# A change to a kernel

A Trainium2 kernel in raw Bass. Each change is traced through the code before it is run; then its result is given, and at the end why.

## The inputs

From the reference program:

~~~python
D_MODEL = 1024
BATCH = 1
SEQ = 256
DEPTH = 2
N_MIXERS = 2
N_A = (DEPTH + 1) // 2
N_B = DEPTH // 2
LRU_WIDTH = D_MODEL
N_LRU_BLOCKS = 4
LRU_BLOCK = LRU_WIDTH // N_LRU_BLOCKS
CONV_WIDTH = 4
LRU_C = 8.0
A_MIN = 0.9
A_MAX = 0.999
HEAD_DIM = 64
N_HEADS = D_MODEL // HEAD_DIM
Q_BLOCK = 128
D_FF = int(math.ceil(8 * D_MODEL / 3 / 256)) * 256
RMS_EPS = 1e-6
DEPTH_2 = 1
MOBA_HEADS = 8
MOBA_HEAD_DIM = 64
MOBA_BLOCK = 256
MOBA_TOPK = 3
MOBA_Q_CHUNK = 64
DIFF_HEADS = 4
DIFF_HEAD_DIM = 64
ATTN_Q_BLOCK = 128
ROPE_THETA = 10000.0
N_GROUPS = 4
EXPERTS_PER_GROUP = 8
N_EXPERTS = N_GROUPS * EXPERTS_PER_GROUP
EXPERT_TOPK = 2
D_EXPERT = 512
NORM_EPS = 1e-6
NEG_INF = -1e30
MOBA_WIDTH = MOBA_HEADS * MOBA_HEAD_DIM
DIFF_QK_WIDTH = DIFF_HEADS * 2 * DIFF_HEAD_DIM
DIFF_V_WIDTH = DIFF_HEADS * 2 * DIFF_HEAD_DIM
_SEGMENTS = (MOBA_WIDTH, MOBA_WIDTH, MOBA_WIDTH, DIFF_QK_WIDTH, DIFF_QK_WIDTH, DIFF_V_WIDTH, D_MODEL, D_MODEL)
IN_WIDTH = sum(_SEGMENTS)
def setup_inputs(seed=0):
    out = dict(first_inputs(seed))
    for name, value in second_inputs(seed + 1).items():
        if name != "x":
            out[name + "_2"] = value
    return out
def setup_inputs(seed=0):
    import zlib
    import numpy as np
    out = dict(_drawn_inputs(seed))
    spreads = {}
    factors = {'lru_gate_b': 8.0,
     'b_ada_2': 3.224,
     'norm1_g_2': 8.0,
     'lambda_q1_2': 8.0,
     'lambda_k1_2': 8.0,
     'lambda_k2_2': 8.0,
     'diff_subln_g_2': 8.0,
     'norm2_g_2': 5.242,
     'b_group_2': 7.684,
     'b_expert_2': 8.0,
     'final_g_2': 2.949}
    for name, (base, spread) in spreads.items():
        noise = np.random.default_rng([zlib.crc32(name.encode()), seed]).standard_normal(out[name].shape)
        drawn = base * np.exp(spread * noise) if base else spread * noise
        out[name] = jnp.asarray(drawn.astype(out[name].dtype))
    for name, factor in factors.items():
        out[name] = (out[name] * factor).astype(out[name].dtype)
    return out
~~~

## The kernel

This version passes the check below. Parts that the changes do not touch are left out, as marked.

~~~python
from contextlib import ExitStack
import numpy as np
import concourse.bass as bass
from concourse import mybir
F32 = mybir.dt.float32
F32R = mybir.dt.float32r
I32 = mybir.dt.int32
ALU = mybir.AluOpType
ACT = mybir.ActivationFunctionType
AX_X = mybir.AxisListType.X
P = 128
SEQ = 256
D = 1024
KC = D // P
TC = SEQ // P
# ... lines 16 to 19 left out
HD = 64
N_EXP, N_GRP, GRP = 32, 4, 8
D_EXP = 512
EC = D_EXP // P
SLOTS = 2 * SEQ
SC = SLOTS // P
WIN = 64
SLOT_PAD = SLOTS + WIN
EPS = 1e-6
SCALE = HD ** -0.5
NEG = -1e30
LAM_INIT = 0.2
# ... lines 32 to 38 stand in the diff
         + [f"ffn0_{i}" for i in range(FFN_STEPS)]
         + ["q0", "q1", "k0", "k1", "v0", "v1", "wo0", "wo1"]
         + [f"ffn1_{i}" for i in range(FFN_STEPS)]
         + ["qm", "km", "vm", "qd", "kd", "vd", "gm0", "gm1", "gd0", "gd1", "pm", "pd", "out0", "out1"])
UNIT = 4096
# ... lines 44 to 47 left out
EXPERT_SLOTS = 3
# ... lines 49 to 65 left out
FIRST_PLACE = {"rec0": 2, "q0": 1}
def ring_places():
    places, at, previous = [], 0, None
    for name in UNITS:
        size = FFN_UNIT if name.startswith("ffn") else UNIT
        if name in FIRST_PLACE:
            at = FIRST_PLACE[name] * UNIT
        elif size != previous or at + size > RING_A:
            at = 0
        places.append((at, size))
        at, previous = at + size, size
    before = []
    for n, (a, s) in enumerate(places):
# ... lines 79 to 85 stand in the diff
            return ctx.enter_context(nc.sbuf_tensor(name, shape, dt))
        def sem(name):
            return ctx.enter_context(nc.semaphore(name))
        with nc.sbuf_tensor("parts", [P, 3 * MATRIX], F32R) as parts:
            pass
        wbuf = sb("wbuf", [P, EXPERT_SLOTS * EXPERT])
        ring_b = wbuf[:, 4 * MATRIX:6 * MATRIX]
        ring_a = wbuf[:, 6 * MATRIX:9 * MATRIX]
        xT = sb("xT", [P, KC, SEQ])
# ... lines 95 to 97 left out
        cst = sb("cst", [P, N_CONST])
        cols = sb("cols", [P, N_ROWS_A + N_ROWS_B])
        rstd = sb("rstd", [P, SEQ])
        ada = sb("ada", [P, 48])
        gain = sb("gain", [P, 2, KC])
        small = sb("small", [P, 400])
        bias36 = sb("bias36", [P, N_GRP + N_EXP])
        info = sb("info", [1, 3 * N_EXP], I32)
        ps = ctx.enter_context(nc.psum_tensor("ps", [P, 8, 512], F32))
        ident = cst[:, C_ID:C_ID + P]
        after = cst[:, C_AFTER:C_AFTER + P]
        before = cst[:, C_BEFORE:C_BEFORE + P]
        ones = cst[:, C_ONES:C_ONES + P]
        rot = cst[:, C_ROT:C_ROT + P]
# ... lines 112 to 117 stand in the diff
            return flat(lo, k * SEQ).rearrange("p (k t) -> p k t", k=k)
        hT = fm(0)
        WORK = 2048
        rec = flat(WORK, KC * (SEQ + 3)).rearrange("p (k t) -> p k t", k=KC)
# ... lines 122 to 125 left out
        xtok = flat(WORK + 2080 + 4096, 2048).rearrange("p (c f) -> p c f", c=TC)
        rows_a = flat(WORK, P)
        rows_b = flat(WORK + P, P)
# ... lines 129 to 140 left out
        vd = flat(WORK + 5120, 1024).rearrange("p (c f) -> p c f", c=TC)
        gm = fm(WORK + 6144)
        TMP = WORK + 8192
        rope = flat(TMP, 512)
        rope_t = flat(TMP + 512, 512)
        rope_u = flat(TMP + 1024, 512)
        ada_acc = flat(WORK + 6144, 1024).rearrange("p (b n) -> p b n", b=2)
        pbuf = [flat(TMP + 384 * i, 384) for i in range(2)]
        ptb = [flat(TMP + 768 + 384 * i, 384) for i in range(2)]
        h2tok = flat(2048, 2048).rearrange("p (c f) -> p c f", c=TC)
        pick = flat(4096, 1024).rearrange("p (c s) -> p c s", c=TC)
# ... lines 152 to 165 stand in the diff
            i = row + (N_ROWS_A if table else 0)
            return cols[:, i:i + 1]
        a_loaded = [sem(f"a_loaded{i}") for i in range(3)]
        fi_loaded = [sem(f"fi_loaded{i}") for i in range(2)]
        fo_loaded = [sem(f"fo_loaded{i}") for i in range(2)]
        unit_summed = sem("unit_summed")
        ada_loaded = [sem(f"ada_loaded{i}") for i in range(2)]
        ada_used = sem("ada_used")
        ada_psum = sem("ada_psum")
        gates_in = sem("gates_in")
        const_in, rows_in, xtok_in, rope_in, route_in = (sem(n) for n in ("const_in", "rows_in", "xtok_in", "rope_in", "route_in"))
        ident_in = sem("ident_in")
        slotno_in = sem("slotno_in")
        lam_in = sem("lam_in")
        tile_done = sem("tile_done")
        evac = [sem(f"evac{b}") for b in range(4)]
        setup_pe, setup_ev = sem("setup_pe"), sem("setup_ev")
        x_ready = sem("x_ready")
        sq_done, sum_done, ms_done, root_done = (sem(n) for n in ("sq_done", "sum_done", "ms_done", "root_done"))
        h_part, h_ready = sem("h_part"), sem("h_ready")
        dve_ch, act_ch = sem("dve_ch"), sem("act_ch")
        pad_zero = sem("pad_zero")
        sp8_ready = sem("sp8_ready")
        conv_done, gate_sum, ta_done, ratio_done, mult_done, y_done = (
            sem(n) for n in ("conv_done", "gate_sum", "ta_done", "ratio_done", "mult_done", "y_done"))
        ffn_g, ffn_gu, ffn_silu, ffn_hid, ffn_hid_hi, ffn_hid_lo = (
            sem(n) for n in ("ffn_g", "ffn_gu", "ffn_silu", "ffn_hid", "ffn_hid_hi", "ffn_hid_lo"))
        fh_hi, fh_lo, fg_hi, fg_lo, fu_hi, fu_lo, fd_hi, fd_lo = (
            sem(n) for n in ("fh_hi", "fh_lo", "fg_hi", "fg_lo", "fu_hi", "fu_lo", "fd_hi", "fd_lo"))
        z_done, soft_done, spm_done, z_read, suf_done, arg_done, w_exp, w_done, o_done, o_evac = (
            sem(n) for n in ("z_done", "soft_done", "spm_done", "z_read", "suf_done", "arg_done", "w_exp", "w_done", "o_done", "o_evac"))
        mod_ready = sem("mod_ready")
        roped = sem("roped")
        s_done, s_max, p_exp, p_norm, t_done, pt_evac, av_done, av_evac = (
            sem(n) for n in ("s_done", "s_max", "p_exp", "p_norm", "t_done", "pt_evac", "av_done", "av_evac"))
        osq_done, osum_done, oms_done, oroot_done, on_ready = (
            sem(n) for n in ("osq_done", "osum_done", "oms_done", "oroot_done", "on_ready"))
# ... lines 203 to 220 stand in the diff
            if name == "gates":
                return v.rearrange("p (g n c d) -> p g n c d", g=2, n=4, c=2)
            if name[:2] in ("lo", "wo", "pm", "pd") or name[:3] == "out":
                return v.rearrange("p (k f) -> p k f", k=4)
# ... lines 225 to 283 left out
        def window(start, w):
            at = nc.s_assert_within(start + w * WIN, 0, SLOTS, skip_runtime_bounds_check_because="w * WIN is less than the expert's slots, which end by SLOTS, or w is 0")
            return bass.ds(at, WIN)
        def start_of(eng, e):
            return eng.value_load(info[0:1, bass.ds(e, 1)], min_val=0, max_val=SLOTS)
        def more_windows(eng, e):
            return (eng.value_load(info[0:1, bass.ds(e + N_EXP, 1)], min_val=0, max_val=SEQ // WIN - 1),
                    eng.value_load(info[0:1, bass.ds(e + 2 * N_EXP, 1)], min_val=0, max_val=SLOTS // WIN))
        def load_gate_up(eng, s, e):
            for m, w in enumerate(("w_gate_2", "w_up_2")):
                eng.dma_start(gu_place[s][:, m], a[w][0, bass.ds(e, 1)].rearrange("e (p k) f -> p (e k) f", k=KC)).then_inc(gu_loaded[s], 16)
        def load_down(eng, s, e):
            eng.dma_start(d_place[s], a["w_down_2"][0, bass.ds(e, 1)].rearrange("e (k p) f -> p (e k) f", p=P)).then_inc(d_loaded[s], 16)
        block = ctx.enter_context(nc.Block())
        @block.sync
        def _(sp):
            sp.dma_start(ident, a["constants"][:, C_ID:C_ID + P]).then_inc(ident_in, 16)
            sp.dma_start(xtok, a["x"][0].rearrange("(c p) f -> p c f", p=P)).then_inc(xtok_in, 16)
            def load_unit(name):
                n = UNIT_NO[name]
                if unit_before[n]:
                    wait_used(sp, unit_before[n])
# ... lines 306 to 313 left out
                sp.dma_start(dst, unit_source(name)).then_inc(a_loaded[s], 16)
            def load_ffn(layer, i, slot, free=None):
                g, u, dn = ffn_views(slot)
                if free is not None:
                    sp.wait_ge(fu_lo, free)
                w_in, w_out = a["ffn_w_in"][layer], a["ffn_w_out"][layer]
                sp.dma_start(g, w_in[:, bass.ds(i * FFN_COLS, FFN_COLS)].rearrange("(k p) n -> p k n", p=P)).then_inc(fi_loaded[slot], 16)
                sp.dma_start(u, w_in[:, bass.ds(i * FFN_COLS + D_FF, FFN_COLS)].rearrange("(k p) n -> p k n", p=P)).then_inc(fi_loaded[slot], 16)
                if free is not None:
                    sp.wait_ge(fd_lo, free)
                sp.dma_start(dn, w_out[bass.ds(i * FFN_COLS, FFN_COLS), :].rearrange("(k p) n -> p k n", p=P)).then_inc(fo_loaded[slot], 16)
            def load_ffn_layer(layer):
                for i in range(2):
                    wait_used(sp, unit_before[UNIT_NO[f"ffn{layer}_{i}"]])
# ... lines 328 to 333 left out
            for name in UNITS:
# ... lines 335 to 339 left out
                if name == "vm":
                    load_gate_up(sp, 0, 0)
                    load_down(sp, 0, 0)
                if name == "vd":
                    load_gate_up(sp, 1, 1)
                    load_down(sp, 1, 1)
                if name == "kd":
                    sp.wait_ge(h_ready, 4 * KC)
                    sp.dma_start(rope, a["rope"]).then_inc(rope_in, 16)
# ... lines 349 to 381 stand in the diff
            pool.dma_start(bias36[:, 0:N_GRP], a["b_group_2"].to_broadcast([P, N_GRP])).then_inc(lam_in, 16)
            pool.dma_start(bias36[:, N_GRP:], a["b_expert_2"].to_broadcast([P, N_EXP])).then_inc(lam_in, 16)
            for i, n in enumerate(("lambda_q1_2", "lambda_k1_2", "lambda_q2_2", "lambda_k2_2")):
                pool.dma_start(small[:, i * HD:(i + 1) * HD], a[n].to_broadcast([P, HD])).then_inc(lam_in, 16)
# ... lines 386 to 391 left out
                pool.wait_ge(w_exp, h + 1)
                nc.gpsimd.tensor_tensor(sk_e[h % 3], sk_e[h % 3], stick, ALU.mult).then_inc(w_done, 1)
            pool.wait_ge(x_ready, 4 * 7)
            pool.dma_start(w_route[:, :, 0:N_GRP], a["w_group_2"][0].rearrange("(k p) n -> p k n", p=P)).then_inc(route_in, 16)
# ... lines 396 to 402 stand in the diff
                n_more, before_more = more_windows(pool, e)
                pool.wait_ge(gu_done[0], e + 1)
# ... lines 405 to 416 stand in the diff
            def link(ins):
                n_chain[0] += 1
                ins.then_inc(act_ch, 1)
                act.wait_ge(act_ch, n_chain[0])
            def norm_square(n):
                for b in range(4):
                    act.wait_ge(x_ready, 4 * n + b + 1)
                    nc.scalar.activation(hT[:, 2 * b:2 * b + 2], xT[:, 2 * b:2 * b + 2], ACT.Square).then_inc(sq_done, 1)
            def norm_root(n):
                act.wait_ge(ms_done, n + 1)
                nc.scalar.activation(rstd[:], rstd[:], ACT.Sqrt).then_inc(root_done, 1)
            def norm_shift(n, shift):
                for k in range(KC):
                    act.wait_ge(h_part, KC * (n - 3) + k + 1)
                    nc.scalar.activation(hT[:, k], hT[:, k], ACT.Identity, bias=ada[:, shift + k:shift + k + 1]).then_inc(h_ready, 1)
# ... lines 432 to 455 left out
            nc.scalar.activation(small[:, 256:264], cols[:, N_ROWS_A + R_C:N_ROWS_A + R_C + 8], ACT.Silu).then_inc(mod_ready, 1)
            link(nc.scalar.activation(small[:, 272:280], lam, ACT.Abs))
            link(nc.scalar.activation(small[:, 272:280], small[:, 272:280], ACT.Exp, scale=-1.0))
            nc.scalar.activation(small[:, 272:280], small[:, 272:280], ACT.Ln, bias=1.0).then_inc(sp8_ready, 1)
# ... lines 460 to 493 left out
            for hf in range(2):
                act.wait_ge(ratio_done, hf + 1)
                half = tb[:, HALF * hf:HALF * hf + HALF]
                nc.scalar.activation(half, half, ACT.Sqrt, scale=2.0).then_inc(mult_done, 1)
            def split_g(slot, loads):
                act.wait_ge(fi_loaded[slot], 32 * loads)
                nc.scalar.activation(fg_part[0], ffn_views(slot)[0], ACT.Copy).then_inc(fg_hi, 1)
            def split_u(slot):
                nc.scalar.activation(fu_part[0], ffn_views(slot)[1], ACT.Copy).then_inc(fu_hi, 1)
            def ffn_norm(n, layer):
# ... lines 504 to 507 left out
                for k in range(KC):
                    act.wait_ge(h_part, KC * layer + k + 1)
                    nc.scalar.activation(h_part_of[0][:, k], hT[:, k], ACT.Copy).then_inc(fh_hi, 1)
            def ffn(layer):
                base = layer * FFN_STEPS
                summed = summed_by(f"ffn{layer}_0")
                def step(s, n, loads, next_loads, before=True):
# ... lines 515 to 518 left out
                    nc.scalar.activation(hid[:, s], ps[:, 2 * s, :], ACT.Silu).then_inc(ffn_silu, 1)
                    if next_loads is not None:
                        split_u(1 - s)
                    act.wait_ge(fo_loaded[s], 16 * loads)
                    if before:
                        act.wait_ge(unit_summed, n - base + summed - 1)
                    nc.scalar.activation(fd_part[0], ffn_views(s)[2], ACT.Copy).then_inc(fd_hi, 1)
# ... lines 526 to 540 left out
            def soft(h):
# ... lines 542 to 547 left out
                nc.scalar.activation(sk_e[b], sk_e[b], ACT.Ln, bias=1.0).then_inc(soft_done, 1)
# ... lines 549 to 551 left out
            def o_copy(c):
                act.wait_ge(o_done, 2 * c + 2)
                nc.scalar.activation(hT[:, c], ps[:, 4 + c % 2, 0:256], ACT.Copy).then_inc(o_evac, 1)
# ... lines 555 to 590 left out
            def pt_copy(u):
# ... lines 592 to 594 left out
                nc.scalar.activation(ptb[u % 2], ps[:, 6, 0:384], ACT.Copy).then_inc(pt_evac, 1)
            def av_copy(u):
                act.wait_ge(av_done, u + 1)
                dst = qm[:, u // 2] if u < 8 else qd[:, u - 8]
                nc.scalar.activation(dst, ps[:, 7, 0:256], ACT.Copy).then_inc(av_evac, 1)
# ... lines 600 to 619 left out
            nc.scalar.activation(fm(0, 4), fm(0, 4), ACT.Sqrt).then_inc(oroot_done, 1)
            norm_square(6)
            norm_root(6)
            norm_shift(6, 24)
            for c in range(TC):
                act.wait_ge(gmax_done, 1)
                ins = nc.scalar.activation(small[:, 100 + 4 * c:104 + 4 * c], small[:, 36 * c:36 * c + 4], ACT.Exp,
                                           bias=small[:, 96 + c:97 + c], accum_out=small[:, 110 + c:111 + c])
            ins.then_inc(gexp_done, 1)
            act.wait_ge(m2_ready, 1)
            nc.scalar.activation(small[:, 114:116], small[:, 112:114], ACT.Exp).then_inc(e2_done, 1)
            for q in range(4):
                act.wait_ge(htok_pe, q + 1)
                nc.scalar.activation(h2tok[:, q // 2, (q % 2) * 512:(q % 2 + 1) * 512], ps[:, q, :], ACT.Copy).then_inc(htok_ev, 1)
# ... lines 634 to 663 stand in the diff
            def link(ins):
                n_chain[0] += 1
                ins.then_inc(dve_ch, 1)
                dve.wait_ge(dve_ch, n_chain[0])
            def norm_scale(n, gains, done=h_part, after=lambda k: None):
                dst = xT if done is x_ready else hT
                dve.wait_ge(sum_done, n + 1)
                nc.vector.tensor_scalar(rstd[:], ps[:, SUM_BANK[n], 0:SEQ], 1.0 / D, EPS, ALU.mult, ALU.add).then_inc(ms_done, 1)
                dve.wait_ge(root_done, n + 1)
                link(nc.vector.reciprocal(rstd[:], rstd[:]))
                for k in range(KC):
                    ins = nc.vector.scalar_tensor_tensor(out=dst[:, k], in0=xT[:, k], scalar=gains(k), in1=rstd[:], op0=ALU.mult, op1=ALU.mult)
                    if done is not x_ready or k % 2 == 1:
                        ins.then_inc(done, 1)
                    after(k)
# ... lines 679 to 732 left out
            def subtract(lo, whole, hi, hi_sem, count, done):
                dve.wait_ge(hi_sem, count)
                nc.vector.tensor_tensor(lo, whole, hi.bitcast(F32), ALU.subtract).then_inc(done, 1)
# ... lines 736 to 742 left out
            def ffn_norm(n, layer, gains):
# ... lines 744 to 747 left out
                nc.vector.nop().then_inc(h_ready, KC)
# ... lines 749 to 800 left out
            nc.vector.scalar_tensor_tensor(out=gain[:, 1], in0=ada[:, 32:40], scalar=1.0, in1=cols[:, N_ROWS_A + R_N2:N_ROWS_A + R_N2 + 8],
                                           op0=ALU.add, op1=ALU.mult).then_inc(mod_ready, 1)
# ... lines 803 to 897 left out
            nc.vector.nop().then_inc(oms_done, 1)
# ... lines 899 to 908 left out
            for i in range(4):
# ... lines 910 to 915 left out
                nc.vector.tensor_tensor(gm[:, 2 * i:2 * i + 2], gm[:, 2 * i:2 * i + 2], g2, ALU.add).then_inc(merged_ready, 1)
            def gated_residual(at, bank0):
                for k in range(KC):
                    ins = nc.vector.scalar_tensor_tensor(out=xT[:, k], in0=ps[:, bank0 + k // 2, (k % 2) * 256:(k % 2 + 1) * 256],
                                                         scalar=ada[:, at + k:at + k + 1], in1=xT[:, k], op0=ALU.mult, op1=ALU.add)
                    if k % 2 == 1:
                        ins.then_inc(x_ready, 1)
# ... lines 923 to 926 left out
            def sm(lo, n=1):
                return small[:, lo:lo + n]
# ... lines 929 to 969 left out
            V.tensor_tensor(sm(320, 64), sm(O1, 64), sm(O2, 64), ALU.add).then_inc(mask_ready, 1)
            dve.wait_ge(pos_done, 1)
            START = 0
            link(V.tensor_copy(sm(32, 32), ps[:, 5, 64:96]))
            link(V.tensor_tensor_scan(sm(START, 32), cst[:, C_ONES:C_ONES + 32], sm(32, 32), 0.0, ALU.mult, ALU.add))
            link(V.tensor_tensor(sm(START, 32), sm(START, 32), sm(32, 32), ALU.subtract))
            both(lambda c: V.tensor_tensor(sm(320 + 32 * c, 32), ps[:, 5, 32 * c:32 * c + 32], sm(START, 32), ALU.add))
            link(V.tensor_tensor(sm(O1, 64), sm(O1, 64), sm(320, 64), ALU.mult))
            link(V.tensor_tensor(sm(O2, 64), sm(O2, 64), sm(320, 64), ALU.mult))
            both(lambda c: V.reduce_sum(sm(384 + c), sm(O1 + 32 * c, 32), AX_X))
            both(lambda c: V.reduce_sum(sm(386 + c), sm(O2 + 32 * c, 32), AX_X))
            dve.wait_ge(slotno_in, 16)
            for c in range(TC):
# ... lines 983 to 993 stand in the diff
            link(V.tensor_tensor_scan(sm(128, 32), cst[:, C_ONES:C_ONES + 32], sm(96, 32), 0.0, ALU.mult, ALU.add))
            link(V.tensor_tensor(sm(128, 32), sm(128, 32), sm(96, 32), ALU.subtract))
# ... lines 996 to 1020 stand in the diff
            def norm_sums(n):
                for k in range(KC):
                    if k % 2 == 0:
                        pe.wait_ge(sq_done, 4 * n + k // 2 + 1)
                    ins = mm(ps[:, SUM_BANK[n], 0:SEQ], ones, hT[:, k], start=(k == 0), stop=(k == KC - 1))
                ins.then_inc(sum_done, 1)
# ... lines 1027 to 1031 left out
            def wait_rows(i, k):
                pe.wait_ge(h_ready, KC * i + k + 1)
# ... lines 1034 to 1061 left out
            nc.tensor.transpose(ps[:, 4, 0:N_ROWS_A], rows_a[0:N_ROWS_A, :], ident[0:N_ROWS_A, 0:N_ROWS_A]).then_inc(setup_pe, 1)
            nc.tensor.transpose(ps[:, 5, 0:N_ROWS_B], rows_b[0:N_ROWS_B, :], ident[0:N_ROWS_B, 0:N_ROWS_B]).then_inc(setup_pe, 1)
# ... lines 1064 to 1082 left out
            for u in range(2):
                wait_unit(pe, f"lo{u}")
# ... lines 1085 to 1145 left out
            def scores(h):
                lo = (h % 2) * HD
# ... lines 1148 to 1151 left out
                mm(b[:, 256:384], k[:, P:], q[:, P:], start=True, stop=True).then_inc(z_done, 1)
            def suffix(h):
# ... lines 1154 to 1158 left out
                mm(b[:, 128:256], ones, sk_p[h % 3][:, 256:384], start=False, stop=True, skip_group_check=True).then_inc(suf_done, 1)
            def values(h):
                lo, c = (h % 2) * HD, h // 2
# ... lines 1162 to 1166 left out
                mm(b[:, 128:256], vtok[:, 1, h * HD:(h + 1) * HD], sk_e[h % 3][:, 256:384], start=False, stop=True, skip_group_check=True).then_inc(o_done, 1)
# ... lines 1168 to 1199 left out
            def softmax_scores(s):
                q, k = (qm, km) if s < 8 else (qd, kd)
                c, lo = (s % 8) // 2, (s % 2) * HD
# ... lines 1203 to 1206 left out
                mm(b[:, 128:384], q[lo:lo + HD, c, P:], k[lo:lo + HD, c, :], start=True, stop=True).then_inc(s_done, 1)
# ... lines 1208 to 1226 left out
            for u in range(12):
# ... lines 1228 to 1253 left out
                mm(b[:, 128:256], v1, pt[:, 256:384], start=False, stop=True, skip_group_check=True).then_inc(av_done, 1)
# ... lines 1255 to 1272 left out
            for c in range(TC):
                for k in range(KC):
                    wait_rows(5, k)
                    ins = mm(ps[:, 4, 36 * c:36 * c + 36], hT[:, k, c * P:(c + 1) * P], w_route[:, k], start=(k == 0), stop=(k == KC - 1))
            ins.then_inc(logit_done, 1)
            for q in range(4):
                for j in range(4):
                    ins = nc.tensor.transpose(ps[:, q, j * P:(j + 1) * P], hT[:, 4 * (q % 2) + j, (q // 2) * P:(q // 2 + 1) * P], ident)
                ins.then_inc(htok_pe, 1)
            pe.wait_ge(mask_ready, 1)
            m0, m1 = small[:, 320:352], small[:, 352:384]
            mm(ps[:, 5, 0:32], before, m0, start=True, stop=True)
            mm(ps[:, 5, 32:64], ones, m0, start=True, stop=False)
            mm(ps[:, 5, 32:64], before, m1, start=False, stop=True)
            mm(ps[:, 5, 64:96], ones, m0, start=True, stop=False)
# ... lines 1288 to 1294 stand in the diff
                for c in range(TC):
# ... lines 1296 to 1311 stand in the diff
                    pe.wait_ge(gu_loaded[s], 32 * loads)
                for k in range(KC):
                    for h in range(2):
                        at = ps[h * WIN:(h + 1) * WIN, 0, :].rearrange("p (m f) -> p m f", m=2)
# ... lines 1316 to 1328 stand in the diff
                        ins = mm(ps[h * WIN:(h + 1) * WIN, 2, :], hidT[:, j, (i // 2) * WIN:(i // 2 + 1) * WIN], d_place[s][:, i, h * 512:(h + 1) * 512],
                                 start=(i == 0), stop=(i == EC - 1))
# ... lines 1331 to 1357 stand in the diff
    table[:, C_ID:C_ID + P] = np.eye(P)
    table[:, C_AFTER:C_AFTER + P] = i[:, None] > i[None, :]
    table[:, C_BEFORE:C_BEFORE + P] = i[:, None] < i[None, :]
    table[:, C_ONES:C_ONES + P] = 1.0
    half = HD // 2
    for o in range(P):
        if o % HD < half:
            table[o + half, C_ROT + o] = -1.0
        else:
            table[o - half, C_ROT + o] = 1.0
    strict = (i[:, None] < i[None, :]).astype(np.float32)
# ... lines 1369 to 1375 stand in the diff
    rope = np.concatenate([np.cos(ang), np.sin(ang)], axis=1).astype(np.float32)
    slots = np.broadcast_to(np.arange(SLOTS, dtype=np.float32), (P, SLOTS)).copy()
    return {"constants": table, "rope": rope, "slot_numbers": slots}
_INS = ["x", "mix_norm", "ffn_norm", "final_norm", "lru_w_in", "lru_b_in", "lru_conv_w", "lru_conv_b", "lru_gate_w", "lru_gate_b",
# ... lines 1380 to 1383 left out
def kernel(**inputs):
    import concourse.bacc as _bacc
    from concourse.bass_utils import run_bass_kernel_spmd as _run
    nc = _bacc.Bacc("TRN2", target_bir_lowering=False, num_devices=1)
    arrays, aps = {}, {}
    given = {name: np.ascontiguousarray(inputs[name]) for name in _INS}
    for name, array in {**given, **constant_arrays()}.items():
# ... lines 1391 to 1397 stand in the diff
~~~

## The check

Each version is built for the chip and then run in the instruction-level simulator with its race detector on. The run must end, and the outputs must be finite and agree with the reference within bounds. A version can fail by a data race, a semaphore race, a deadlock, NaN or inf, wrong values, a read of memory that it has not written, or a refusal by the build. The simulator fills memory that was never written with NaN and refuses most reads of bytes that still belong to an earlier tile. The race detector takes semaphore waits and drains, with what follows from them, as order. Queue order serves between TensorE's matmuls and transposes, except in the row-tile case below; on another engine it does not order a compute instruction's write after an earlier compute instruction's read, whatever the distance. It also counts as data races, when nothing orders them, two engines on one PSUM bank and 32-partition quadrant, reads included; two matmuls from different row tiles of one tiling mode into one bank and quadrant; and two Pool instructions in which different Q7 cores both read or both write the same 16 partitions, the cores being counted from each operand's start partition. A wait on an engine's compute instruction covers its earlier compute instructions. Most reads of SBUF or PSUM bytes last written under another tensor's name are refused, padding included.

## Change 1, to the kernel above

~~~diff
--- before.py
+++ after.py
@@ -32,7 +32,8 @@
 HALF = KC // 2
 C_ID, C_AFTER, C_BEFORE, C_ONES, C_ROT, C_STICK, C_NEG = 0, 128, 256, 384, 512, 640, 1024
 C_IOTA = 1408
-N_CONST = C_IOTA + GRP
+C_ROW = C_IOTA + GRP
+N_CONST = C_ROW + 1
 R_MIX, R_FFN, R_BIN, R_CW, R_CB, R_GB, R_LAM, R_BOUT, R_FIN1, N_ROWS_A = 0, 16, 32, 48, 80, 88, 104, 112, 120, 128
 R_N1, R_N2, R_FIN, R_ADA, R_SUB, R_C, N_ROWS_B = 0, 8, 16, 24, 72, 73, 81
 UNITS = ([f"rec{i}" for i in range(2)] + [f"gb{i}" for i in range(2)] + ["gates"] + [f"lo{i}" for i in range(2)]
@@ -79,7 +80,7 @@
         clash = [m for m in range(n) if places[m][0] < a + s and a < places[m][0] + places[m][1]]
         before.append(UNITS[max(clash)] if clash else None)
     return places, before
-def program(nc, a, ys, out):
+def program(nc, a, out):
     places, unit_before = ring_places()
     with ExitStack() as ctx:
         def sb(name, shape, dt=F32):
@@ -112,6 +113,7 @@
         stick = cst[:, C_STICK:C_STICK + 384]
         negm = cst[:, C_NEG:C_NEG + 384]
         iota8 = cst[:, C_IOTA:C_IOTA + GRP]
+        row_no = cst[:, C_ROW:C_ROW + 1]
         def flat(lo, n):
             return big[:, lo:lo + n]
         def fm(lo, k=KC):
@@ -152,14 +154,17 @@
         slot_no = flat(5120, SLOTS)
         pick_t = flat(5632, SLOTS)
         xs = flat(5120, KC * SLOT_PAD).rearrange("p (k s) -> p k s", k=KC)
-        combT = flat(9728, SC * SEQ).rearrange("p (s t) -> p s t", s=SC)
-        comb = flat(10752, 1024).rearrange("p (c s) -> p c s", c=TC)
+        spread = flat(10752, 1024).rearrange("p (j t) -> p j t", j=2)
+        slot_bc, weight_bc = flat(9728, 512), flat(10240, 512)
+        diag_g = flat(10752, KC * P).rearrange("p (k j) -> p k j", k=KC)
         xw = [flat(2048 + i * KC * WIN, KC * WIN).rearrange("p (k s) -> p k s", k=KC) for i in range(EXPERT_SLOTS)]
         xw_more = flat(3584, KC * WIN).rearrange("p (k s) -> p k s", k=KC)
         silE, hidE = flat(4096, 256), flat(4352, 256)
         hidT = flat(4608, 2 * P).rearrange("p (j s) -> p j s", j=2)
-        yE = flat(0, 512)
-        ystok = flat(5120, SC * D).rearrange("p (s f) -> p s f", s=SC)
+        yE = [flat(512 * q, 512) for q in range(2)]
+        comb = [flat(1024 + 256 * q, SEQ) for q in range(2)]
+        comb_t = [flat(1536 + 256 * q, SEQ) for q in range(2)]
+        row_slot, row_slot_t = flat(4864, SEQ // WIN * N_EXP), flat(1536, SEQ // WIN * N_EXP)
         otok = flat(2048, 2048).rearrange("p (c f) -> p c f", c=TC)
         w_route = flat(WORK + 9728 - KC * 36, KC * 36).rearrange("p (k n) -> p k n", k=KC)
         def col(row, table=0):
@@ -203,18 +208,20 @@
         merged_ready = sem("merged_ready")
         logit_done, gexp_done, gmax_done, e2_done, m2_ready, mask_ready, pos_done = (
             sem(n) for n in ("logit_done", "gexp_done", "gmax_done", "e2_done", "m2_ready", "mask_ready", "pos_done"))
-        htok_pe, htok_ev, pick_ready, comb_ready, gather_pe, gather_ev, combT_pe, combT_ev = (
-            sem(n) for n in ("htok_pe", "htok_ev", "pick_ready", "comb_ready", "gather_pe", "gather_ev", "combT_pe", "combT_ev"))
+        htok_pe, htok_ev, pick_ready, spread_ready, gather_pe, gather_ev, spread_pe, spread_ev = (
+            sem(n) for n in ("htok_pe", "htok_ev", "pick_ready", "spread_ready", "gather_pe", "gather_ev", "spread_pe", "spread_ev"))
         info_ready = sem("info_ready")
         gu_loaded = [sem(f"gu_loaded{i}") for i in range(EXPERT_SLOTS)]
         d_loaded = [sem(f"d_loaded{i}") for i in range(EXPERT_SLOTS)]
-        gu_used, d_used = sem("gu_used"), sem("d_used")
         def steps(name):
             return [sem(f"{name}_first"), sem(f"{name}_more")]
-        xw_ready, gu_done, silu_done, hid_done, hidT_pe, hidT_ev, down_done, y_ev, y_stored = (
-            steps(n) for n in ("xw_ready", "gu_done", "silu_done", "hid_done", "hidT_pe", "hidT_ev", "down_done", "y_ev", "y_stored"))
-        ystok_in = sem("ystok_in")
-        y2_done, fin_pe, fin_ev, stored = (sem(n) for n in ("y2_done", "fin_pe", "fin_ev", "stored"))
+        xw_ready, gu_done, silu_done, hid_done, hidT_pe, hidT_ev, down_done, y_ev, comb_ready = (
+            steps(n) for n in ("xw_ready", "gu_done", "silu_done", "hid_done", "hidT_pe", "hidT_ev", "down_done", "y_ev", "comb_ready"))
+        more_done, expert_done = sem("more_done"), sem("expert_done")
+        first_zero, diag_ready = sem("first_zero"), sem("diag_ready")
+        y2_done, fin_sum, fin_ms, fin_root, fin_rstd, fin_pe, stored = (
+            sem(n) for n in ("y2_done", "fin_sum", "fin_ms", "fin_root", "fin_rstd", "fin_pe", "stored"))
+        fin_ev = [sem(f"fin_ev{c}") for c in range(TC)]
         def unit_view(name):
             at, _ = places[UNIT_NO[name]]
             v = ring_a[:, at:at + UNIT]
@@ -349,33 +356,20 @@
             wait_used(sp, "out1")
             load_gate_up(sp, 2, 2)
             load_down(sp, 2, 2)
-            def store_window(q, count, slots):
-                sp.wait_ge(y_ev[q], count + 2 - q)
-                for h in range(2):
-                    sp.dma_start(ys[slots, h * 512:(h + 1) * 512], yE[h * WIN:(h + 1) * WIN, :]).then_inc(y_stored[q], 16)
-            def store_expert(e):
-                start = start_of(sp, e)
-                n_more, before_more = more_windows(sp, e)
-                store_window(0, e, window(start, 0))
-                with sp.If(n_more > 0), sp.Fori(0, n_more) as w:
-                    store_window(1, before_more + w, window(start, w + 1))
-            def store_and_load(e, s):
-                store_expert(e)
+            def load_next(e, s):
+                sp.wait_ge(expert_done, e + 1)
                 load_gate_up(sp, s, e + EXPERT_SLOTS)
                 load_down(sp, s, e + EXPERT_SLOTS)
             sp.wait_ge(info_ready, 1)
             with sp.Fori(0, (N_EXP - EXPERT_SLOTS) // EXPERT_SLOTS) as j:
                 for s in range(EXPERT_SLOTS):
-                    store_and_load(EXPERT_SLOTS * j + s, s)
+                    load_next(EXPERT_SLOTS * j + s, s)
             for e in range(N_EXP - N_EXP % EXPERT_SLOTS - EXPERT_SLOTS, N_EXP - EXPERT_SLOTS):
-                store_and_load(e, e % EXPERT_SLOTS)
-            for e in range(N_EXP - EXPERT_SLOTS, N_EXP):
-                store_expert(e)
-            sp.wait_ge(y_stored[0], 32 * N_EXP + 32)
-            sp.dma_start(ystok, ys[0:SLOTS, :].rearrange("(s p) f -> p s f", p=P)).then_inc(ystok_in, 16)
-            sp.wait_ge(fin_ev, 4)
-            sp.dma_start(out[0].rearrange("(c p) f -> p c f", p=P), otok).then_inc(stored, 16)
-            sp.wait_ge(stored, 16)
+                load_next(e, e % EXPERT_SLOTS)
+            for c in range(TC):
+                sp.wait_ge(fin_ev[c], 2)
+                sp.dma_start(out[0, c * P:(c + 1) * P, :], otok[:, c]).then_inc(stored, 16)
+            sp.wait_ge(stored, 16 * TC)
         @block.gpsimd
         def _(pool):
             pool.dma_start(cst[:, P:], a["constants"][:, P:]).then_inc(const_in, 16)
@@ -396,7 +390,6 @@
             pool.dma_start(w_route[:, :, N_GRP:], a["w_expert_2"][0].rearrange("(k p) n -> p k n", p=P)).then_inc(route_in, 16)
             pool.dma_start(slot_no, a["slot_numbers"]).then_inc(slotno_in, 16)
             pool.wait_ge(gather_ev, KC + 1)
-            pool.wait_ge(combT_ev, 2)
             pool.wait_ge(info_ready, 1)
             def expert(e, s):
                 start = start_of(pool, e)
@@ -405,12 +398,16 @@
                 nc.gpsimd.tensor_copy(xw[s], xs[:, :, window(start, 0)]).then_inc(xw_ready[0], 1)
                 with pool.If(n_more > 0), pool.Fori(0, n_more) as w:
                     nc.gpsimd.tensor_copy(xw_more, xs[:, :, window(start, w + 1)]).then_inc(xw_ready[1], 1)
-                    pool.wait_ge(y_stored[1], 32 * (before_more + w) + 32)
+                    pool.wait_ge(more_done, before_more + w + 1)
             with pool.Fori(0, N_EXP // EXPERT_SLOTS) as j:
                 for s in range(EXPERT_SLOTS):
                     expert(EXPERT_SLOTS * j + s, s)
             for e in range(N_EXP - N_EXP % EXPERT_SLOTS, N_EXP):
                 expert(e, e % EXPERT_SLOTS)
+            pool.wait_ge(spread_ev, 2)
+            for k in range(KC):
+                ins = nc.gpsimd.tensor_scalar(diag_g[:, k], ident, col(R_FIN + k, 1), None, ALU.mult)
+            ins.then_inc(diag_ready, 1)
         @block.scalar
         def _(act):
             n_chain = [0]
@@ -634,30 +631,32 @@
             for k in range(KC):
                 act.wait_ge(gather_pe, k + 1)
                 nc.scalar.activation(xs[:, k, 0:SLOTS], ps[:, k % 4, :], ACT.Copy).then_inc(gather_ev, 1)
-            for q in range(2):
-                act.wait_ge(combT_pe, q + 1)
-                nc.scalar.activation(combT[:, 2 * q:2 * q + 2], ps[:, 4 + q, :], ACT.Copy).then_inc(combT_ev, 1)
+            act.wait_ge(spread_pe, 1)
+            nc.scalar.activation(slot_bc, ps[:, 4, :], ACT.Identity, bias=1.0).then_inc(spread_ev, 1)
+            act.wait_ge(spread_pe, 2)
+            nc.scalar.activation(weight_bc, ps[:, 5, :], ACT.Copy).then_inc(spread_ev, 1)
             act.wait_ge(info_ready, 1)
-            def act_window(q, count, e):
+            def act_window(q, count):
                 act.wait_ge(gu_done[q], count + (1 if q else 1 + EXPERT_SLOTS))
                 nc.scalar.activation(silE, ps[:, 0, 0:256], ACT.Silu).then_inc(silu_done[q], 1)
                 act.wait_ge(down_done[q], count + 1)
-                act.wait_ge(y_stored[0], 32 * e + 32 * (q + 1))
-                nc.scalar.activation(yE, ps[:, 2, :], ACT.Copy).then_inc(y_ev[q], 1)
-            nc.scalar.activation(small[:, 264:265], small[:, 256:257], ACT.Silu)
+                nc.scalar.activation(yE[q], ps[:, 2, :], ACT.Copy).then_inc(y_ev[q], 1)
+            nc.scalar.activation(small[:, 388:389], ones[:, 0:1], ACT.Silu)
             nc.scalar.nop().then_inc(y_ev[0], 1)
-            nc.scalar.nop().then_inc(y_stored[0], 32)
             with act.Fori(0, N_EXP) as e:
                 n_more, before_more = more_windows(act, e)
-                act_window(0, e, e)
+                act_window(0, e)
                 with act.If(n_more > 0), act.Fori(0, n_more) as w:
-                    act_window(1, before_more + w, e)
-                    act.wait_ge(y_stored[1], 32 * (before_more + w) + 32)
+                    act_window(1, before_more + w)
+                    act.wait_ge(more_done, before_more + w + 1)
+            nc.scalar.activation(small[:, 388:389], ones[:, 0:1], ACT.Sqrt)
             norm_square(7)
-            norm_root(7)
-            for q in range(4):
-                act.wait_ge(fin_pe, q + 1)
-                nc.scalar.activation(otok[:, q // 2, (q % 2) * 512:(q % 2 + 1) * 512], ps[:, q, :], ACT.Copy).then_inc(fin_ev, 1)
+            act.wait_ge(fin_ms, 1)
+            nc.scalar.activation(small[:, 390:392], small[:, 390:392], ACT.Sqrt).then_inc(fin_root, 1)
+            act.wait_ge(fin_rstd, 1)
+            for c in range(TC):
+                act.wait_ge(fin_pe, 2 * c + 1)
+                nc.scalar.activation(otok[:, c, 0:512], ps[:, 2 * c, :], ACT.Identity, scale=small[:, 392 + c:393 + c]).then_inc(fin_ev[c], 1)
         @block.vector
         def _(dve):
             n_chain = [0]
@@ -983,11 +982,6 @@
                 link(V.tensor_scalar(pick_t, slot_no, sm(384 + c), None, ALU.is_equal))
                 link(V.scalar_tensor_tensor(out=pick[:, c], in0=slot_no, scalar=sm(386 + c), in1=pick_t, op0=ALU.is_equal, op1=ALU.add))
             V.nop().then_inc(pick_ready, 1)
-            for c in range(TC):
-                link(V.tensor_scalar(pick_t, slot_no, sm(384 + c), sm(154 + c), ALU.is_equal, ALU.mult))
-                link(V.tensor_scalar(comb[:, c], slot_no, sm(386 + c), sm(156 + c), ALU.is_equal, ALU.mult))
-                link(V.tensor_tensor(comb[:, c], comb[:, c], pick_t, ALU.add))
-            V.nop().then_inc(comb_ready, 1)
             link(V.tensor_scalar(sm(96, 32), sm(32, 32), float(WIN), None, ALU.is_gt))
             for w in range(2, SEQ // WIN):
                 link(V.scalar_tensor_tensor(out=sm(96, 32), in0=sm(32, 32), scalar=float(w * WIN), in1=sm(96, 32), op0=ALU.is_gt, op1=ALU.add))
@@ -996,25 +990,50 @@
             V.tensor_copy(info[:, 0:32], small[0:1, 0:32])
             V.tensor_copy(info[:, 32:64], small[0:1, 96:128])
             V.tensor_copy(info[:, 64:96], small[0:1, 128:160]).then_inc(info_ready, 1)
+            for i, lo in enumerate((384, 386, 154, 156)):
+                for c in range(TC):
+                    ins = V.tensor_scalar(spread[:, i // 2, (i % 2) * SEQ + c * P:(i % 2) * SEQ + (c + 1) * P], ident, sm(lo + c), None, ALU.mult)
+            ins.then_inc(spread_ready, 1)
+            for w in range(SEQ // WIN):
+                V.tensor_scalar(row_slot_t[:, w * N_EXP:(w + 1) * N_EXP], sm(START, 32), row_no, float(w * WIN + 1), ALU.add, ALU.add)
+                ins = V.tensor_scalar(sm(160 + w * N_EXP, 32), sm(32, 32), float(-w * WIN), row_no, ALU.add, ALU.is_gt)
+            link(ins)
+            V.memset(yE[0], 0.0)
+            V.memset(comb[0], 0.0).then_inc(first_zero, 1)
+            V.nop().then_inc(comb_ready[0], 1)
             dve.wait_ge(gather_pe, KC)
+            V.tensor_tensor(row_slot, row_slot_t, sm(160, 128), ALU.mult)
             link(V.memset(xs[:, :, SLOTS:], 0.0))
             V.nop().then_inc(gather_ev, 1)
             dve.wait_ge(info_ready, 1)
-            dve.wait_ge(combT_ev, 2)
-            def dve_window(q, count):
+            dve.wait_ge(spread_ev, 2)
+            def dve_window(q, count, at):
                 dve.wait_ge(silu_done[q], count + 1)
                 V.tensor_tensor(hidE, silE, ps[:, 0, 256:512], ALU.mult).then_inc(hid_done[q], 1)
                 dve.wait_ge(hidT_pe[q], count + 1)
                 V.tensor_copy(hidT, ps[:, 1, 0:2 * P].rearrange("p (j s) -> p j s", j=2)).then_inc(hidT_ev[q], 1)
+                for i in range(2):
+                    ins = V.scalar_tensor_tensor(out=(comb, comb_t)[i][q], in0=slot_bc[:, i * SEQ:(i + 1) * SEQ], scalar=row_slot[:, bass.ds(at, 1)],
+                                                 in1=weight_bc[:, i * SEQ:(i + 1) * SEQ], op0=ALU.is_equal, op1=ALU.mult)
+                ins.then_inc(comb_ready[q], 1)
+                dve.wait_ge(comb_ready[q], 2 * count + (1 if q else 2))
+                V.tensor_tensor(comb[q], comb[q], comb_t[q], ALU.add).then_inc(comb_ready[q], 1)
             with dve.Fori(0, N_EXP) as e:
                 n_more, before_more = more_windows(dve, e)
-                dve_window(0, e)
+                dve_window(0, e, e)
                 with dve.If(n_more > 0), dve.Fori(0, n_more) as w:
-                    dve_window(1, before_more + w)
-                    dve.wait_ge(y_stored[1], 32 * (before_more + w) + 32)
+                    dve_window(1, before_more + w, nc.s_assert_within(e + (w + 1) * N_EXP, 0, SEQ // WIN * N_EXP - 1, skip_runtime_bounds_check_because="w + 1 is less than the windows of a whole sequence"))
+                    dve.wait_ge(more_done, before_more + w + 1)
             dve.wait_ge(y2_done, 1)
-            gated_residual(40, 0)
-            norm_scale(7, lambda k: col(R_FIN + k, 1), h_ready)
+            gated_residual(40, 4)
+            dve.wait_ge(fin_sum, 1)
+            V.tensor_scalar(small[:, 390:392], ps[:, 0, 0:TC], 1.0 / D, EPS, ALU.mult, ALU.add).then_inc(fin_ms, 1)
+            dve.wait_ge(fin_root, 1)
+            V.reciprocal(small[:, 392:394], small[:, 390:392]).then_inc(fin_rstd, 1)
+            dve.wait_ge(fin_rstd, 1)
+            for c in range(TC):
+                dve.wait_ge(fin_pe, 2 * c + 2)
+                V.tensor_scalar(otok[:, c, 512:1024], ps[:, 2 * c + 1, :], small[:, 392 + c:393 + c], None, ALU.mult).then_inc(fin_ev[c], 1)
         @block.tensor
         def _(pe):
             mm = nc.tensor.matmul
@@ -1288,7 +1307,6 @@
             mm(ps[:, 5, 64:96], ones, m1, start=False, stop=True).then_inc(pos_done, 1)
             pe.wait_ge(htok_ev, 4)
             pe.wait_ge(pick_ready, 1)
-            pe.wait_ge(comb_ready, 1)
             for k in range(KC):
                 if k >= 4:
                     pe.wait_ge(gather_ev, k - 3)
@@ -1296,16 +1314,20 @@
                     turned = h2tok[:, c].rearrange("t (p k) -> t k p", k=KC)[:, k]
                     ins = mm(ps[:, k % 4, :], turned, pick[:, c], start=(c == 0), stop=(c == TC - 1))
                 ins.then_inc(gather_pe, 1)
+            pe.wait_ge(spread_ready, 1)
             for q in range(2):
-                for s in range(2):
-                    for c in range(TC):
-                        ins = nc.tensor.transpose(ps[:, 4 + q, s * 256 + c * P:s * 256 + (c + 1) * P],
-                                                  comb[:, c, (2 * q + s) * P:(2 * q + s + 1) * P], ident)
-                ins.then_inc(combT_pe, 1)
+                mm(ps[:, 4 + q, :], ones, spread[:, q], start=True, stop=True).then_inc(spread_pe, 1)
             pe.wait_ge(gather_ev, KC + 1)
-            pe.wait_ge(combT_ev, 2)
+            pe.wait_ge(spread_ev, 2)
             pe.wait_ge(info_ready, 1)
-            def pe_window(q, count, e, s, loads, load):
+            def combine(q, start=False, stop=False):
+                for j in range(HALF):
+                    for h in range(2):
+                        at = HALF * h + j
+                        ins = mm(ps[:, 4 + at // 2, (at % 2) * SEQ:(at % 2 + 1) * SEQ], yE[q][h * WIN:(h + 1) * WIN, j * P:(j + 1) * P], comb[q][h * WIN:(h + 1) * WIN, :],
+                                 start=(start and at % 2 == 0), stop=stop, skip_group_check=True)
+                return ins
+            def pe_window(q, count, s, loads, load, between):
                 x = xw_more if q else xw[s]
                 pe.wait_ge(xw_ready[q], count + 1)
                 if q == 0:
@@ -1316,13 +1338,13 @@
                         ins = mm(at, x[:, k], gu_place[s][:, :, k, h * 256:(h + 1) * 256], start=(k == 0), stop=(k == KC - 1))
                 ins.then_inc(gu_done[q], 1)
                 loaded = load()
+                between()
                 pe.wait_ge(hid_done[q], count + 1)
                 for j in range(2):
                     ins = nc.tensor.transpose(ps[:, 1, j * P:(j + 1) * P], hidE[:, j * P:(j + 1) * P], ident)
                 ins.then_inc(hidT_pe[q], 1)
                 if q == 0:
                     pe.wait_ge(d_loaded[s], 16 * loads)
-                pe.wait_ge(y_ev[0], e + 1 + q)
                 pe.wait_ge(hidT_ev[q], count + 1)
                 for i, j in enumerate((0, 1, 0, 1)):
                     for h in range(2):
@@ -1331,27 +1353,42 @@
                 ins.then_inc(down_done[q], 1)
                 return loaded
             def expert(e, s, loads):
-                n_more, before_more = pe_window(0, e, e, s, loads, lambda: more_windows(pe, e))
+                def combine_previous():
+                    pe.wait_ge(y_ev[0], e + 1)
+                    pe.wait_ge(comb_ready[0], 2 * e + 1)
+                    combine(0)
+                n_more, before_more = pe_window(0, e, s, loads, lambda: more_windows(pe, e), combine_previous)
                 with pe.If(n_more > 0), pe.Fori(0, n_more) as w:
-                    pe_window(1, before_more + w, e, s, None, lambda: None)
-                    pe.wait_ge(y_stored[1], 32 * (before_more + w) + 32)
+                    pe.wait_ge(y_ev[0], e + 2)
+                    pe_window(1, before_more + w, s, None, lambda: None, lambda: None)
+                    pe.wait_ge(y_ev[1], before_more + w + 1)
+                    pe.wait_ge(comb_ready[1], 2 * (before_more + w) + 2)
+                    combine(1).then_inc(more_done, 1)
+                nc.tensor.nop().then_inc(expert_done, 1)
             nc.tensor.nop().then_inc(gu_done[0], EXPERT_SLOTS)
+            pe.wait_ge(first_zero, 1)
+            combine(0, start=True)
             with pe.Fori(0, N_EXP // EXPERT_SLOTS) as j:
                 for s in range(EXPERT_SLOTS):
                     expert(EXPERT_SLOTS * j + s, s, j + 1)
             for e in range(N_EXP - N_EXP % EXPERT_SLOTS, N_EXP):
                 expert(e, e % EXPERT_SLOTS, e // EXPERT_SLOTS + 1)
-            pe.wait_ge(ystok_in, 16)
-            for f in range(KC):
-                for s in range(SC):
-                    ins = mm(ps[:, f // 2, (f % 2) * 256:(f % 2 + 1) * 256], ystok[:, s, f * P:(f + 1) * P], combT[:, s], start=(s == 0), stop=(s == SC - 1))
-            ins.then_inc(y2_done, 1)
-            norm_sums(7)
-            for q in range(4):
-                for j in range(4):
-                    wait_rows(6, 4 * (q % 2) + j)
-                    ins = nc.tensor.transpose(ps[:, q, j * P:(j + 1) * P], hT[:, 4 * (q % 2) + j, (q // 2) * P:(q // 2 + 1) * P], ident)
-                ins.then_inc(fin_pe, 1)
+            pe.wait_ge(y_ev[0], N_EXP + 1)
+            pe.wait_ge(comb_ready[0], 2 * N_EXP + 1)
+            combine(0, stop=True).then_inc(y2_done, 1)
+            for k in range(KC):
+                if k % 2 == 0:
+                    pe.wait_ge(sq_done, 4 * 7 + k // 2 + 1)
+                for c in range(TC):
+                    ins = mm(ps[:, 0, c:c + 1], hT[:, k, c * P:(c + 1) * P], ones[:, 0:1], start=(k == 0 and c == 0), stop=(k == KC - 1), skip_group_check=True)
+            ins.then_inc(fin_sum, 1)
+            pe.wait_ge(diag_ready, 1)
+            pe.wait_ge(fin_ms, 1)
+            for c in range(TC):
+                for k in range(KC):
+                    ins = mm(ps[:, 2 * c + k // HALF, (k % HALF) * P:(k % HALF + 1) * P], xT[:, k, c * P:(c + 1) * P], diag_g[:, k], start=True, stop=True)
+                    if k % HALF == HALF - 1:
+                        ins.then_inc(fin_pe, 1)
 def constant_arrays():
     i = np.arange(P)
     table = np.zeros((P, N_CONST), np.float32)
@@ -1369,7 +1406,8 @@
     table[:, C_STICK:C_STICK + 384] = np.concatenate([strict, np.ones((P, P)), strict], axis=1)
     causal = np.where(i[None, :] <= i[:, None], 0.0, NEG)
     table[:, C_NEG:C_NEG + 384] = np.concatenate([causal, np.zeros((P, P)), causal], axis=1)
-    table[:, C_IOTA:] = np.arange(GRP)
+    table[:, C_IOTA:C_IOTA + GRP] = np.arange(GRP)
+    table[:, C_ROW] = i % WIN
     inv = (1.0 / (np.float32(10000.0) ** (np.arange(0, HD, 2, dtype=np.float32) / np.float32(HD)))).astype(np.float32)
     ang = (inv[:, None] * np.arange(SEQ, dtype=np.float32)[None, :]).astype(np.float32)
     ang = ang[i % half]
@@ -1391,7 +1429,6 @@
         arrays[f"in_{name}"] = array
         aps[name] = nc.dram_tensor(f"in_{name}", array.shape, mybir.dt.from_np(array.dtype), kind="ExternalInput").ap()
     out = nc.dram_tensor("out", (1, SEQ, D), F32, kind="ExternalOutput").ap()
-    ys = nc.dram_tensor("ys", (SLOT_PAD, D), F32).ap()
-    program(nc, aps, ys, out)
+    program(nc, aps, out)
     result = _run(nc, [arrays], core_ids=[0])
     return result.results[0]["out"]
~~~

### Trace

1. The diff, hunk by hunk.
 - Constants: `C_ROW` adds one column, `row_no` = partition mod 64.
 - `program` loses `ys`.
 - Views: `spread` 10752..11776, `slot_bc` 9728..10240, `weight_bc` 10240..10752, `diag_g` over `spread`, `yE` 0..1024, `comb` 1024..1536, `comb_t` 1536..2048, `row_slot` 4864..4992, `row_slot_t` 1536..1664.
 - Semaphores: `spread_*`, `comb_ready` pair, `more_done`, `expert_done`, `first_zero`, `diag_ready`, `fin_*`.
 - sync: the store and reload of `ys` go; loads wait on `expert_done`.
 - Pool: waits `more_done`; builds `diag_g`.
 - Scalar: spread copies from banks 4 and 5, `yE[q]`, final scale.
 - Vector: the old `comb` loop goes; `spread` comes after the `info` copies; window tables, per-window `comb`, final half.
 - Tensor: spread matmuls, `combine` into banks 4 to 7, token-major final norm in banks 0 to 3.

2. `combine`: do different row tiles meet in one bank? For h=0, `at` = 0..3, so `4 + at // 2` gives banks 4, 4, 5, 5. For h=1, `at` = 4..7 gives banks 6, 6, 7, 7. Row tile 0 stays in 4 and 5, row tile 64 in 6 and 7. `start=(start and at % 2 == 0)` clears each bank once, and the odd half finds clear bits and overwrites, as the Trainium skill's PSUM page allows for one `first_mm` per bank. Windows use banks 0, 1 and 2 only, so the open sums survive.

3. First trip of `combine(0, start=True)`. PE has waited `spread_ev` 2 (banks 4 and 5 read) and `first_zero` 1. The increment is on `V.memset(comb[0], 0.0)`, and the earlier `V.memset(yE[0], 0.0)` on the same engine is covered. Those bytes were `hT` (0..2048). PE's last reads of it, logits and the htok transposes, precede `pos_done`, for which the Vector engine waited. Closed.

4. `comb_ready[0]` by hand. The nop makes 1. Window 0: the second product makes 2, `wait_ge(..., 2*0+2)` passes, and the sum makes 3. Window e ends at 2e+3. PE's `combine_previous` waits 2e+1: 1 at e=0, 33 at e=16, 63 at e=31; the last combine waits 65 = 2*31+3. Can the Vector engine overwrite `comb[0]` early? It first waits `hidT_pe[0]` e+1, which PE issues after `between()`. Can `yE[0]` be overwritten early? Its copy waits `down_done[0]` e+1, later still. Bank 2 is rewritten only after PE waited `y_ev[0]` e+1.

5. Further windows: `comb_ready[1]` goes 1, 2 for count 0; the Vector wait is 2*count+1 and PE's is 2*count+2. `y_ev[1]` is waited at count+1, then `combine(1)` raises `more_done`, on which Pool, Scalar and Vector wait. No cycle: PE waits for `y_ev[0]` e+2, which needs only `down_done[0]` e+1.

6. `expert_done` is raised by `nc.tensor.nop()` after the down matmuls, and sync then reloads `gu_place` and `d_place`. The Trainium skill's PSUM page warns that an increment on a trailing nop is not a completion signal; with no further window nothing waits for the down matmuls before it. On silicon this is a hazard. The check states that a wait on an engine's compute instruction covers its earlier compute instructions, so the detector probably takes it as order. It stays as a lesser risk.

7. Table bytes. `row_slot_t` shares 1536..1664 with `comb_t[0]`; it is read into `row_slot` before the linked memset of `xs` and the `gather_ev` nop, for which PE waits before any window, and the Vector engine writes `comb_t[0]` only after `hidT_pe`. `row_slot` overlaps `pick` (4096..5120), and it is written after `dve.wait_ge(gather_pe, KC)`. `sm(160, 128)` takes columns 160..288; the dummy activation moved to 388 to keep clear. Absent rows give 0, while `slot_bc` holds slot + 1, so they match nothing.

8. What does `spread` read? `for i, lo in enumerate((384, 386, 154, 156))` reads columns 384..387 (slots) and 154..157 (the two weights per token). The old `comb` loop read the same `sm(154 + c)` and `sm(156 + c)`, but it stood before the extra-window counts. Are 154..157 still the weights at the new place?

9. The unchanged lines just before are `link(V.tensor_tensor_scan(sm(128, 32), ...))` and `link(V.tensor_tensor(sm(128, 32), sm(128, 32), sm(96, 32), ALU.subtract))`. `sm(lo, n)` is `small[:, lo:lo + n]`, so these write columns 128..159; `small[0:1, 128:160]` in the `info` copy confirms the width. Columns 154..157 now hold the exclusive prefix of extra windows for experts 26, 27, 28 and 29. Old order: weights read, then overwritten. New order: scan, subtract, `info` copies, then `spread`. Every line from the removed loop to `spread` is printed, and none restores the weights.

10. Consequence. `weight_bc` receives, for every token, the same small integers: choice 1 gets counts of experts 26 and 27 by token half, choice 2 those of 28 and 29. Real weights are per-token fractions. `scalar_tensor_tensor(... op1=ALU.mult)` multiplies the match mask by these integers, so `comb` carries 0 or a whole number. The expert term in `gated_residual(40, 4)` is dropped or scaled by an integer. All values are finite, written and ordered by `link`, so no detector objects.

11. The final part, for other failures. `norm_square(7)` waits `x_ready` raised by `gated_residual`, which follows `y2_done`. The sums go to bank 0 columns 0 and 1, with the start only at k=0, c=0. `fin_ms` protects bank 0 before the diagonal matmuls. `diag_g` overlaps `spread`, but Pool waits `spread_ev` 2. Scalar reads banks 0 and 2, Vector 1 and 3, each after its `fin_pe` count (1, 3 and 2, 4). `otok` (2048..4096) overlaps `xw`, whose last PE read precedes `fin_pe`. Each `fin_ev[c]` reaches 2. No fault here.

12. Weighing. The overwritten routing weights are certain on every schedule and show only against the reference. The PE nop before weight reloads is the only competing risk, and the check's rule of coverage answers it. The forecast is finite but wrong outputs, from `spread` reading columns 154..157 after the scan of `sm(128, 32)`.

Verdict before the run: it gives wrong values (chance of passing: 4 in 100).

### Result

The version failed with a data race.

~~~text
RaceCondition: Single-core race (core 0)
WRITE(wbuf) without proper synchronization with prior op READ(wbuf) which is PE instruction #4452, but this WRITE is only synchronized with PE instructions through #4451. The current op is SDMA packets on HWDGE queue of SP (qSPDynamicHW) engines 0,1,2,3,4,5,6,7,8,9,10,11,12,13,14,15 (#116 on engine 0).
Prior Instruction I-6243 :  PE Matmult wait:S[hidT_ev_first]>=R[PE_tmp_6168] out=[dt.float32@ps_set+1024:[[4096, 64], [1, 512]]] in=[dt.float32@wbuf_set+8192:[[36864, 128], [1, 512]], dt.float32@big_set+4608:[[11776, 128], [1, 64]]] start_tensor_calc=True stop_tensor_calc=False tile_size=(128, 64) tile_position=(0, 0) 
Current Instruction I-281 :  SP DMACopy out=[dt.float32@wbuf_set+8192:[[36864, 128], [1024, 4], [1, 1024]], R64[SP_bcreg0_lo:SP_bcreg0_hi]] in=[dt.float32@in_w_down_2_set:R[SP_tmp_277][[1024, 128], [131072, 4], [1, 1024]], R64[SP_bcreg0_lo:SP_bcreg0_hi]] queue=qSPDynamicHW mode=Copy oob_is_err=True cce_op=AluOpType.bypass single_packet=False ant_dge_precooked=True  update:S[d_loaded0]+=16
~~~

## Trying a fix

Step 6: SDMA #116's `w_down_2` write is ordered only through PE #4451, leaving matmul #4452 (I-6243) uncovered by `expert_done`'s nop. Sync must also wait for `down_done[0]`, sparing PE a stall. Steps 8 to 10 hold too: `spread` must precede the scan over columns 154..157.

~~~diff
--- before.py
+++ after.py
@@ -359,4 +359,5 @@
             def load_next(e, s):
                 sp.wait_ge(expert_done, e + 1)
+                sp.wait_ge(down_done[0], e + 1)
                 load_gate_up(sp, s, e + EXPERT_SLOTS)
                 load_down(sp, s, e + EXPERT_SLOTS)
@@ -983,4 +984,8 @@
                 link(V.scalar_tensor_tensor(out=pick[:, c], in0=slot_no, scalar=sm(386 + c), in1=pick_t, op0=ALU.is_equal, op1=ALU.add))
             V.nop().then_inc(pick_ready, 1)
+            for i, lo in enumerate((384, 386, 154, 156)):
+                for c in range(TC):
+                    ins = V.tensor_scalar(spread[:, i // 2, (i % 2) * SEQ + c * P:(i % 2) * SEQ + (c + 1) * P], ident, sm(lo + c), None, ALU.mult)
+            ins.then_inc(spread_ready, 1)
             link(V.tensor_scalar(sm(96, 32), sm(32, 32), float(WIN), None, ALU.is_gt))
             for w in range(2, SEQ // WIN):
@@ -991,8 +996,4 @@
             V.tensor_copy(info[:, 32:64], small[0:1, 96:128])
             V.tensor_copy(info[:, 64:96], small[0:1, 128:160]).then_inc(info_ready, 1)
-            for i, lo in enumerate((384, 386, 154, 156)):
-                for c in range(TC):
-                    ins = V.tensor_scalar(spread[:, i // 2, (i % 2) * SEQ + c * P:(i % 2) * SEQ + (c + 1) * P], ident, sm(lo + c), None, ALU.mult)
-            ins.then_inc(spread_ready, 1)
             for w in range(SEQ // WIN):
                 V.tensor_scalar(row_slot_t[:, w * N_EXP:(w + 1) * N_EXP], sm(START, 32), row_no, float(w * WIN + 1), ALU.add, ALU.add)
~~~

The last down matmul of a first window raises `down_done[0]`, so the reload follows every read there; further windows are covered because PE waits for `y_ev[1]` before the nop. Later increments follow the counted ones. `spread` now reads the weights, and the next `link` orders those reads before the scan. It reuses the bytes of the old `comb` at the same point. The main risk is a later fault that the race hid. Chance of passing: 84 in 100.

The patched version passed the check.

The run passed with all three hunks together; neither the wait nor the move of `spread` was run alone, nor was the patched version run on a chip. The wait cures the reload race, and the move keeps the weights for `spread`. One small safe overlap is given up: `load_gate_up` now waits for the down matmuls too, although the matmuls that read `gu_place` had already completed. "Sync must also wait" is too strong: a PE wait on `down_done[0]` before the nop could order it too.

## Why change 1 failed

The Trainium skill's PSUM page decides the case: a sequencer's nop waits only for dispatch of earlier engine instructions, so its increment is no completion signal. Before the change, sync waited for `y_ev[0]`, which follows `down_done[0]`, before each reload. For the routing weights the rule is that a read has to precede the write that reuses its columns; the old `comb` loop stood before the scan.

A run on the chip could give wrong values: the DMA may overwrite weights that a matmul is still streaming.

The trace in hindsight. Step 6 found the lines and the skill's warning, then set them aside with "A wait on an engine's compute instruction covers its earlier compute instructions". It took a nop for an engine instruction; the PSUM page it cited separates sequencer-only instructions from those. The printed code had an attached signal, `down_done[0]`, that `load_next` did not use. Step 12 repeated the error by ranking this as answered.

Steps 8 to 10 describe a second fault that holds by the printed lines. The failing run stopped at the race, so its wrong values were not shown; the patched version moves `spread` before the scan.

Step 11's claim that `otok` is safe because the last PE read of `xw` precedes `fin_pe` holds.

To carry over. When a change replaces a wait on stored results by a semaphore raised on a TensorE nop, check that the consumer, here a DMA reloading weights, is also ordered after the completion of the last matmul that reads those bytes, for instance by an increment attached to that matmul or to a later one. When a block is moved down, check that no line it now follows overwrites what it reads.
